# A change to a kernel

A Trainium2 kernel in raw Bass for eight cores. Each change is traced through the code before it is run; then its result is given, and at the end why.

## The inputs

From the reference program:

~~~python
D_MODEL = 1024
BATCH = 8
SEQ = 2048
DEPTH = 2
DEC_BATCH = 128
DEC_SEQ = 4
PAST_LEN = 16384
PAGE_SIZE = 128
EXPAND = 2
D_MIX = EXPAND * D_MODEL
D_A = D_MIX // 2
D_B = D_MIX - D_A
N_HEADS_A = 8
HEAD_DIM_A = D_A // N_HEADS_A
N_HEADS_B = 8
CONV_A_W = 31
CONV_B_W = 3
D_IN = 3 * D_A + 4 * D_B
RMS_EPS = 1e-6
LN_EPS = 1e-5
kernel_name = "hybrid_conformer_shortconv_decode_step"
def setup_inputs(seed: int = 0) -> dict:
    key = jax.random.key(seed)
    ks = jax.random.split(key, 14)
    f32 = jnp.float32
    x_prompt = jax.random.normal(ks[0], (BATCH, SEQ, D_MODEL), f32)
    x_sample = jax.random.normal(ks[1], (DEC_BATCH, DEC_SEQ, D_MODEL), f32)
    state_conv_a = 0.5 * jax.random.normal(ks[2], (DEPTH, DEC_BATCH, CONV_A_W - 1, D_A), f32)
    state_conv_b = 0.5 * jax.random.normal(ks[3], (DEPTH, DEC_BATCH, CONV_B_W - 1, D_B), f32)
    norm_g = 1.0 + 0.02 * jax.random.normal(ks[4], (DEPTH, D_MODEL), f32)
    w_in = jax.random.normal(ks[5], (DEPTH, D_MODEL, D_IN), f32) * D_MODEL ** -0.5
    conv_a_w = jax.random.normal(ks[6], (DEPTH, CONV_A_W, D_A), f32) * CONV_A_W ** -0.5
    conv_a_b = 0.01 * jax.random.normal(ks[7], (DEPTH, D_A), f32)
    ln_a_g = 1.0 + 0.02 * jax.random.normal(ks[8], (DEPTH, D_A), f32)
    ln_a_b = 0.01 * jax.random.normal(ks[9], (DEPTH, D_A), f32)
    conv_b_w = jax.random.normal(ks[10], (DEPTH, CONV_B_W, D_B), f32) * CONV_B_W ** -0.5
    w_out = jax.random.normal(ks[11], (DEPTH, D_MIX, D_MODEL), f32) * D_MIX ** -0.5
    final_g = 1.0 + 0.02 * jax.random.normal(ks[12], (D_MODEL,), f32)
    return {"x_prompt": x_prompt, "x_sample": x_sample,
            "state_conv_a": state_conv_a, "state_conv_b": state_conv_b,
            "norm_g": norm_g, "w_in": w_in, "conv_a_w": conv_a_w, "conv_a_b": conv_a_b,
            "ln_a_g": ln_a_g, "ln_a_b": ln_a_b, "conv_b_w": conv_b_w, "w_out": w_out,
            "final_g": final_g}
~~~

## The kernel

This version passes the check below. Parts that the changes do not touch are left out, as marked.

~~~python
from contextlib import ExitStack
import numpy as np
import concourse.bass as bass
import concourse.mybir as mybir
from concourse.bass_utils import run_bass_kernel_spmd
F32 = mybir.dt.float32
BF16 = mybir.dt.bfloat16
AF = mybir.ActivationFunctionType
ALU = mybir.AluOpType
N_CORES = 8
D = 1024
DEPTH = 2
SEQ = 2048
NS = 16
DS = 4
NSD = NS * DS
T = SEQ + NSD
KC = 8
WA = 31
WB = 3
RMS_EPS = 1e-6
LN_EPS = 1e-5
BLOCKS = [(0, 424), (424, 424), (848, 424), (1272, 424), (1696, 416)]
NB = len(BLOCKS)
BW = 424
NPL = SEQ - BLOCKS[-1][0]
NW = 10
HP = 16
HQ = NPL // 2
QN = SEQ // 2
UQ = HP + QN
UHN = (WA - 1) * NS
USW = NS * (WA - 1 + DS)
NM = 4
NT = 8
RW = BW + 4 * (NM - 1)
NR = 2
NSQ = 4
VHN = (WB - 1) * NS
VSW = NS * (WB - 1 + DS)
A, B = "A", "B"
class Rot:
    def __init__(self, ids):
        self.ids = list(ids)
        self.i = 0
    def next(self):
        v = self.ids[self.i % len(self.ids)]
        self.i += 1
        return v
def weight_order():
    order, at = [], {}
# ... lines 52 to 66 left out
W_ORDER, W_AT = weight_order()
def weight_user():
    user = {}
    for (kind, l, n), i in W_AT.items():
        if kind == A:
            for k, what in enumerate(("gate", "val", "z")):
                user[i + k] = (what, 8 * l + n, NB - 1)
        elif kind == B:
            for k, what in enumerate(("bz", "bg", "bc", "bh")):
                user[i + k] = (what, 8 * l + n, NB - 1)
        else:
            for k in range(4):
                user[i + k] = ("out", 4 * l + n, NB - 1, KC - 1)
    return user
W_USER = weight_user()
def plan():
    out = []
    th, tt, d2, ac, rr, banks = Rot(range(2)), Rot(range(2)), Rot(range(2)), Rot(range(2)), Rot(range(3)), Rot(range(8))
    w = {"loaded": 0, "dead": 0}
    def add(what, *key, at=None):
        out.append((what, key, at))
    def wload(n, gate=None):
        for _ in range(n):
            if w["loaded"] < len(W_ORDER) and w["loaded"] < w["dead"] + NW:
                add("wload", w["loaded"], at=gate)
                w["loaded"] += 1
    def wneed(i):
        wload(i - w["loaded"])
    def squares(n, b):
        for kp in range(4):
            add("sq", n, b, kp)
    def sums(n, b, bank):
        for kp in range(4):
            add("ss", n, b, kp, at=bank)
    def root(n, b):
        add("rr", n, b, at=rr.next())
    def stats(n, b, bank):
        squares(n, b)
        sums(n, b, bank)
        root(n, b)
    def apply(n, b, ks=range(KC)):
        for k in ks:
            add("ha", n, b, k)
    def final(b, ks, split=False):
        for k in ks:
            if split:
                add("fscale", b, k)
                add("fmul", b, k)
            else:
                add("fin", b, k)
            if k % 2:
                add("ystore", b, k // 2)
    def norm(n, b, ks):
        if n < DEPTH:
            apply(n, b, ks)
        else:
            final(b, ks)
    def conv(h, p, bk):
        for half in range(2):
            add("conv", h, p, half, at=bk[half])
        for half in range(2):
            add("cast", h, p, half, at=bk[half])
    bd = {}
    def mean(h, b, bank):
        add("mean", h, b, at=bank)
        add("d2", h, b, at=(bank, d2.next()))
        bd[h, b] = bank
    def var(h, b, bank):
        add("var", h, b, at=bank)
    def rstd(h, b, bank):
        add("rstd", h, b, at=(bank, 2 if b == NB - 1 else b % 2))
    tt_of = {}
    def norm_tt(h, b):
        tt_of[h, b] = tt.next()
        add("tt", h, b, at=(bd[h, b], tt_of[h, b]))
    def silu(h, b):
        add("silu", h, b, at=tt_of[h, b])
    def y(h, b):
        add("y", h, b, at=tt_of[h, b])
    th_of = {}
    def tanh(h, b, bank):
        th_of[h, b] = th.next()
        add("tanh", h, b, at=(bank, th_of[h, b]))
    def glu(h, b, bank):
        add("u", h, b, at=(bank, th_of[h, b]))
        add("copy", h, b)
    def pipe(at, b, cur, prev, prev2):
        tail = cur is None and b == 3
        if at == 0 and tail:
            var(prev, 4, 7)
            rstd(prev, 4, 7)
        if at == 1:
            if b == 3 and prev is not None and not tail:
                var(prev, 4, 7)
            if b == 1 and prev is not None:
                bk = (1, 7) if cur is not None else (6, 7)
                for i in range(2):
                    var(prev, 2 + i, bk[i])
                for i in range(2):
                    rstd(prev, 2 + i, bk[i])
            if b == 4 and cur is not None:
                for i in range(2):
                    var(cur, i, 2 + i)
                for i in range(2):
                    rstd(cur, i, 2 + i)
                if prev is not None:
                    rstd(prev, 4, 7)
            if b == 3 and cur is not None:
                conv(cur, 0, (4, 5))
            if b == 0 and prev is not None:
                conv(prev, 1, (4, 5))
            if b == 2 and prev is not None:
                conv(prev, 2, (6, 7))
            if b == 0 and prev is not None and prev != 0:
                y(prev, 0)
                y(prev, 1)
            if b == 2 and prev is not None:
                y(prev, 2)
                y(prev, 3)
            if b == 4 and cur is None:
                y(prev, 4)
        if at == 2:
            if b == 0 and prev is not None:
                mean(prev, 2, 4)
            if b == 2 and prev is not None:
                mean(prev, 4, 6)
            if b == 3 and cur is not None:
                mean(cur, 0, 4)
            if b == 1 and prev is not None:
                norm_tt(prev, 2)
                norm_tt(prev, 3)
            if b == 4 and cur is not None:
                norm_tt(cur, 0)
                norm_tt(cur, 1)
            if tail:
                norm_tt(prev, 4)
        if at == 3:
            if b == 0 and prev is not None:
                mean(prev, 3, 5)
            if b == 3 and cur is not None:
                mean(cur, 1, 5)
            if b == 0 and prev2 is not None:
                y(prev2, 4)
            if b == 1 and prev is not None:
                silu(prev, 2)
                silu(prev, 3)
            if b == 4 and cur is not None:
                silu(cur, 0)
                silu(cur, 1)
            if tail:
                silu(prev, 4)
    def late_single(b, prev2):
        if b == 0 and prev2 is not None:
            norm_tt(prev2, 4)
            silu(prev2, 4)
    def out_block(o, b, next_bank, hook=None):
        for m in range(KC):
            bk = next_bank()
            add("out", o, b, m, at=bk)
            add("add", o, b, m, at=bk)
            if hook is not None:
                hook(m)
    def samples(h):
        j = h % 8
        w["dead"] += 3
        if j == 7:
            wload(1)
        add("samp", h, 0)
        wload(1 if j == 7 else 2)
        add("samp", h, 1)
        if j < 7:
            add("hista", h + 1)
    step_banks = ((2, 3, 1), (0, 2, 3), (1, 0, 2), (3, 1, 2), (0, 1, 0))
    def first_head():
        wneed(3)
        bk = [((0, 1, 2), (3, 4, 5))[b % 2] for b in range(NB - 1)]
        def gate(b):
            add("gate", 0, b, at=bk[b][0])
        def value_z(b):
            add("val", 0, b, at=bk[b][1])
            add("z", 0, b, at=bk[b][2])
        def evac(b):
            tanh(0, b, bk[b][0])
            glu(0, b, bk[b][1])
            add("sz", 0, b, at=bk[b][2])
        stats(0, 0, 6)
        add("cw_a", 0)
        add("cw_b")
        add("bias", at=7)
        add("cbias", at=7)
        apply(0, 0)
        gate(0)
        stats(0, 1, 7)
        apply(0, 1)
        value_z(0)
        stats(0, 2, 6)
        apply(0, 2)
        gate(1)
        value_z(1)
        evac(0)
        evac(1)
        add("cmat16")
        add("prep", 0)
        stats(0, 3, 7)
        apply(0, 3)
        gate(2)
        value_z(2)
        stats(0, 4, 6)
        evac(2)
        apply(0, 4, range(4))
        gate(3)
        value_z(3)
        add("hista", 0)
        evac(3)
        wload(1, gate=("u", 0, 3))
        sg, sv, sz = step_banks[4]
        conv(0, 0, (6, 7))
        apply(0, 4, range(4, 8))
        add("hist", 0)
        add("gate", 0, 4, at=sg)
        tanh(0, 4, sg)
        mean(0, 0, 6)
        add("val", 0, 4, at=sv)
        glu(0, 4, sv)
        mean(0, 1, 7)
        add("z", 0, 4, at=sz)
        add("sz", 0, 4, at=sz)
        var(0, 0, 4)
        var(0, 1, 5)
        rstd(0, 0, 4)
        rstd(0, 1, 5)
        add("prep", 1)
        samples(0)
    def a_step(h, b, cur, prev, prev2):
        l, j = divmod(h, 8)
        sg, sv, sz = step_banks[b]
        def extra(at):
            if h == 1 and b == 0:
                if at == 0:
                    norm_tt(0, 0)
                    norm_tt(0, 1)
                elif at == 1:
                    silu(0, 0)
                    silu(0, 1)
                elif at == 2:
                    y(0, 0)
                    y(0, 1)
            if h == 8:
                if b < 3 and at == 2:
                    apply(1, b + 2)
                if b == 0 and at == 1:
                    squares(1, 4)
                elif b == 0 and at == 3:
                    sums(1, 4, 6)
                    root(1, 4)
        pipe(0, b, cur, prev, prev2)
        extra(0)
        add("gate", h, b, at=sg)
        tanh(h, b, sg)
        pipe(1, b, cur, prev, prev2)
        late_single(b, prev2)
        extra(1)
        add("val", h, b, at=sv)
        glu(h, b, sv)
        pipe(2, b, cur, prev, prev2)
        extra(2)
        add("z", h, b, at=sz)
        add("sz", h, b, at=sz)
        pipe(3, b, cur, prev, prev2)
        extra(3)
        if b == NB - 1:
            samples(h)
        elif b == 2:
            wload((0, 2, 3, 3, 2, 3, 3, 3)[j], gate=("u", h, 2))
    pend = []
    def taps(h, b, acc):
        add("taps", h, b, at=acc)
    def flush():
        while pend:
            h, b = pend.pop(0)
            acc = ac.next()
            taps(h, b, acc)
            add("yb", h, b, at=acc)
    def b_step(h, b, first, mid=None):
        l, j = divmod(h, 8)
        last = b == NB - 1
        prev = 8 * l + 7
        if first:
            bz, bg, bc, bh = ((2, 3, 0, 1), (0, 1, 2, 3), (0, 1, 2, 3), (2, 3, 0, 1), (0, 1, 2, 3))[b]
            pipe(0, b, None, prev, prev - 1)
        else:
            bz, bg = banks.next(), banks.next()
        add("bz", h, b, at=bz)
        if b == 2:
            add("bhist", h)
        if first:
            pipe(1, b, None, prev, prev - 1)
        add("szb", h, b, at=bz)
        if first:
            late_single(b, prev - 1)
        add("bg", h, b, at=bg)
        add("gbz", h, b, at=bg)
        if first:
            pipe(2, b, None, prev, prev - 1)
        if pend and pend[0][1] % 2:
            flush()
        if not first:
            bc = banks.next()
        slot = th.next()
        add("bc", h, b, at=bc)
        add("cg", h, b, at=(bc, slot))
        if mid is not None:
            mid()
        if not first:
            bh = banks.next()
        add("bh", h, b, at=bh)
        if first:
            pipe(3, b, None, prev, prev - 1)
        add("v", h, b, at=(bh, slot))
        if not first:
            flush()
        pend.append((h, b))
        if last and not first:
            flush()
    add("consts")
    wload(1)
    wload(2, gate=("x", 0, 3))
    add("um")
    wload(2)
    b0_rot = ((2, 3, 6, 7, 0, 1), (0, 1, 4, 5, 6, 7, 2, 3), (0, 1, 4, 5, 2, 3), (2, 3, 4, 5, 0, 1), (0, 1, 4, 5, 6, 7, 2, 3))
    out_rot = ((0, 2, 3, 1), (1, 0, 2, 1, 0, 2, 3, 2), (3, 1, 0, 2), (0, 3, 2, 1), (2, 3, 1, 2, 3, 1, 0, 3))
    for l in range(DEPTH):
        for j in range(8):
            h = 8 * l + j
            if h == 0:
                first_head()
                continue
            prev = h - 1 if j else None
            prev2 = h - 2 if j > 1 else None
            wneed(W_AT[A, l, j] + (7 if j == 4 else 3))
            for b in range(NB):
                a_step(h, b, h, prev, prev2)
                if j == 4 and b >= 1:
                    out_block(4 * l, b - 1, Rot(out_rot[b]).next)
                if j == 5 and b == 0:
                    out_block(4 * l, NB - 1, Rot(out_rot[b]).next)
                    w["dead"] += 4
                if b == 0 and j == 0:
                    add("hista", h)
                if b == 3:
                    add("hist", h)
                    if j + 1 < 8:
                        add("prep", h + 1)
        if l == 0:
            add("histb")
        for j in range(8):
            h = 8 * l + j
            o = {0: 1, 3: 2, 7: 3}.get(j)
            wneed(W_AT[B, l, j] + (8 if o else 4))
            if j == 6 and l + 1 < DEPTH:
                add("prep", 8)
            if l == 0 and j == 1:
                add("cw_a", 1)
            if l == 0 and j in (1, 4):
                add("oacopy", j // 4)
            n = l + 1
            end = n == DEPTH
            def out_norm(b):
                if j == 7 and b == 1:
                    stats(n, 0, banks.next())
                def hook(m):
                    if j != 7 or b == 0:
                        return
                    if b == 1 and m >= 4:
                        norm(n, 0, [2 * m - 8, 2 * m - 7])
                    elif b in (2, 3) and m == 1:
                        stats(n, b - 1, banks.next())
                        if end:
                            final(b - 1, range(4), True)
                    elif b == 4 and m == 0:
                        squares(n, 3)
                        if end:
                            final(2, range(4, KC), True)
                    elif b == 4 and m == 4:
                        sums(n, 3, banks.next())
                        root(n, 3)
                        if end:
                            final(3, range(4), True)
                out_block(4 * l + o, b, banks.next, hook)
                if j == 7 and b == 3 and end:
                    final(1, range(4, KC))
                elif j == 7 and b == 4:
                    norm(n, 3 if end else 1, range(4 if end else 0, KC))
            for b in range(NB):
                if j == 0:
                    b_step(h, b, True)
                    if b == NB - 1:
                        w["dead"] += 4
                    wload(4)
                    out_block(4 * l + o, b, Rot(b0_rot[b]).next)
                    if b == 1:
                        add("astore", l)
                    if b % 2:
                        hp, bp = pend.pop(0)
                        acc = ac.next()
                        taps(hp, bp, acc)
                        add("yb", hp, bp, at=acc)
                    elif b == NB - 1:
                        flush()
                else:
                    b_step(h, b, False, (lambda: out_norm(b - 2)) if o and b >= 2 else None)
                    if b == NB - 1:
                        w["dead"] += 4
                    wload(4)
            if j == 7:
                add("bstore", l)
            if o and j:
                out_norm(NB - 2)
                out_norm(NB - 1)
            if o:
                w["dead"] += 4
    stats(DEPTH, NB - 1, banks.next())
    final(NB - 1, range(KC))
    return out
PLAN = plan()
SIGNALS = {"taps": lambda h, b: 7 if b == NB - 1 else 3, "rr": lambda n, b: 2, "rstd": lambda h, b: 2,
           "samp": lambda h, half: 6,
           "u": lambda h, b: 4 if b == NB - 1 else 1, "v": lambda h, b: 4 if b == NB - 1 else 1}
def counts():
    table, total = {}, {}
    for what, key, _ in PLAN:
        total[what] = total.get(what, 0) + SIGNALS.get(what, lambda *k: 1)(*key)
        table[(what, *key)] = total[what]
    return table
COUNT = counts()
RR_SLOT = {key: at for what, key, at in PLAN if what == "rr"}
RR_BANK = {(key[0], key[1]): at for what, key, at in PLAN if what == "ss"}
D2_SLOT = {key: at[1] for what, key, at in PLAN if what == "d2"}
class Once:
    def __init__(self, engine):
        self.engine = engine
        self.seen = {}
    def wait_ge(self, sem, value):
        if self.seen.get(sem.num, 0) < value:
            self.engine.wait_ge(sem, value)
            self.seen[sem.num] = value
def build_nc():
    nc = bass.Bass("TRN2", target_bir_lowering=False)
    es = ExitStack()
    def din(name, shape, dt=F32):
        return nc.dram_tensor(name, list(shape), dt, kind="ExternalInput").ap()
    def dout(name, shape, dt=F32):
        return nc.dram_tensor(name, list(shape), dt, kind="ExternalOutput").ap()
# ... lines 520 to 536 left out
    def sb(name, shape, dt):
        return es.enter_context(nc.sbuf_tensor(name, list(shape), dt))
# ... lines 539 to 543 left out
    usam = sb("usam", [128, USW], BF16)
    rep = sb("rep", [128, NR, NT, RW], BF16)
    wsl = sb("wsl", [128, NW, 1024], BF16)
    wc = sb("wc", [128, 2, NM * NT, 32], BF16)
# ... lines 548 to 570 left out
    psum = es.enter_context(nc.psum_tensor("ps", [128, 8, 512], F32))
    stage_sem = {what: es.enter_context(nc.semaphore("s_" + what)) for what in dict.fromkeys(s[0] for s in PLAN)}
    def dma_sem(name):
        return es.enter_context(nc.semaphore("d_" + name))
    x_in = [[dma_sem(f"x{b}_{q}") for q in range(4)] for b in range(NB)]
    w_in = [dma_sem(f"w{i}") for i in range(NW)]
    hista_in = [dma_sem(f"hista{i}") for i in range(2)]
    rep_in = [dma_sem(f"rep{i}") for i in range(NR)]
    vecs_in, cmat_in, cwa_in, cwb_in, histb_in, um_in = [dma_sem(n) for n in ("vecs", "cmat", "cwa", "cwb", "histb", "um")]
    y_out = [dma_sem(f"y{q}") for q in range(4)]
    a_out, b_out, copy_out = dma_sem("a_out"), dma_sem("b_out"), dma_sem("copy_out")
    def done(what, *key, less=0):
        return stage_sem[what], COUNT[(what, *key)] - less
    def weight(i):
        return w_in[i % NW], 16 * (i // NW + 1)
    def copied(h, p):
        n = 3 * h + p
        return rep_in[n % NR], 128 * (n // NR + 1)
    def bank(i, n):
        return psum[:, i, 0:n]
    def sz_slot(h, b):
        return b if b < NB - 1 else NB - 1 + h % 2
    def cols(b):
        return BLOCKS[b]
    def bias_of(h):
        return cbias[:, h:h + 1]
    def finals(b):
        return [(f, b, k) for k in range(KC) for f in ("fin", "fmul") if (f, b, k) in COUNT]
    def tensor(e):
        pe = Once(e)
        emptied = {}
        def claim(bk):
            if bk in emptied:
                pe.wait_ge(*done(*emptied[bk]))
        def project(i, l, b, bk, what):
            c0, n = cols(b)
            slot = i % NW
            pe.wait_ge(*weight(i))
            claim(bk)
            for k in range(KC):
                pe.wait_ge(*done("ha", l, b, k))
                mm = e.matmul(bank(bk, n), lhsT=wsl[:, slot, k * 128:(k + 1) * 128], rhs=h_sb[:, k, c0:c0 + n],
                              start=(k == 0), stop=(k == KC - 1))
            mm.then_inc(stage_sem[what], 1)
        for what, key, at in PLAN:
# ... lines 616 to 627 left out
            elif what == "bias":
# ... lines 629 to 632 left out
                emptied[at] = ("cbias",)
            elif what in ("gate", "val", "z"):
                h, b = key
                l, j = divmod(h, 8)
                project(W_AT[A, l, j] + ("gate", "val", "z").index(what), l, b, at, what)
                emptied[at] = ({"gate": "tanh", "val": "u", "z": "sz"}[what], h, b)
            elif what in ("bz", "bg", "bc", "bh"):
                h, b = key
# ... lines 641 to 643 left out
            elif what == "conv":
                h, p, half = key
                n = HQ if p == 2 else BW
                pe.wait_ge(*done("prep", h))
                pe.wait_ge(*copied(h, p))
                claim(at)
                for m in range(NM):
                    for q in range(4):
                        t, off = 4 * half + q, 4 * (NM - 1 - m)
                        mm = e.matmul(psum[32 * q:32 * q + 32, at, 0:n], lhsT=wc[:, h % 2, NM * t + m, :],
                                      rhs=rep[:, (3 * h + p) % NR, t, off:off + n],
                                      start=(m == 0), stop=(m == NM - 1), tile_position=(0, 32 * q), skip_group_check=True)
                mm.then_inc(stage_sem["conv"], 1)
# ... lines 657 to 696 left out
    def scalar(e):
        act = Once(e)
        root_free, th_free, sz_free, d2_free = {}, {}, {}, {}
        for what, key, at in PLAN:
# ... lines 701 to 731 left out
            elif what == "rr":
# ... lines 733 to 740 left out
                root_free[at] = [("ha", n, b, KC - 1)] if n < DEPTH else finals(b)
            elif what == "tanh":
                h, b = key
                bk, slot = at
                n = cols(b)[1]
                act.wait_ge(*done("gate", h, b))
                if slot in th_free:
                    act.wait_ge(*done(*th_free[slot]))
                e.activation(out=th_t[:, slot, 0:n], in_=bank(bk, n), func=AF.Tanh, scale=0.5).then_inc(stage_sem["tanh"], 1)
                th_free[slot] = ("u", h, b)
            elif what == "cg":
# ... lines 752 to 801 left out
    def vector(e):
        dve = Once(e)
        tt_free, acc_free = {}, {}
        for what, key, at in PLAN:
# ... lines 806 to 847 left out
                if h:
                    dve.wait_ge(*done("samp", h - 1, 1))
                e.tensor_scalar_mul(out=usam[:, 0:UHN], in0=hista[:, h % 2, 0:UHN], scalar1=2.0).then_inc(stage_sem["hist"], 1)
            elif what == "u":
                h, b = key
                bk, slot = at
                l, j = divmod(h, 8)
                n = cols(b)[1]
                q0 = HP + BW * (b // 2)
                dve.wait_ge(*done("tanh", h, b))
                dve.wait_ge(*done("val", h, b))
                if h:
                    for p in range(b // 2, min(b // 2 + 2, 3)):
                        dve.wait_ge(*copied(h - 1, p))
                if b < NB - 1:
                    e.scalar_tensor_tensor(out=ubuf[:, b % 2, q0:q0 + n], in0=th_t[:, slot, 0:n], scalar=1.0, in1=bank(bk, n),
                                           op0=ALU.add, op1=ALU.mult).then_inc(stage_sem["u"], 1)
                    continue
                hw = (WA - 1) // 2
                e.scalar_tensor_tensor(out=ubuf[:, :, q0:q0 + HQ], in0=th_t[:, slot, 0:NPL].rearrange("r (p q) -> r p q", p=2), scalar=1.0,
                                       in1=bank(bk, NPL).rearrange("r (p q) -> r p q", p=2),
                                       op0=ALU.add, op1=ALU.mult).then_inc(stage_sem["u"], 1)
                if h:
                    dve.wait_ge(*done("samp", h - 1, 1))
                e.scalar_tensor_tensor(out=usam[:, UHN:USW], in0=th_t[:, slot, NPL:n], scalar=1.0, in1=psum[:, bk, NPL:n],
                                       op0=ALU.add, op1=ALU.mult).then_inc(stage_sem["u"], 1)
                if l:
                    dve.wait_ge(b_out, 32 * l)
                e.scalar_tensor_tensor(out=oa_t[:, j, 0:hw], in0=th_t[:, slot, HQ - hw:HQ], scalar=1.0, in1=psum[:, bk, HQ - hw:HQ],
                                       op0=ALU.add, op1=ALU.mult).then_inc(stage_sem["u"], 1)
                e.scalar_tensor_tensor(out=oa_t[:, j, hw:], in0=th_t[:, slot, NPL - hw:n], scalar=1.0, in1=psum[:, bk, NPL - hw:n],
                                       op0=ALU.add, op1=ALU.mult).then_inc(stage_sem["u"], 1)
            elif what == "cast":
                h, p, half = key
                n = HQ if p == 2 else BW
                dve.wait_ge(*done("conv", h, p, half))
                if p:
                    dve.wait_ge(*done("mean", h, 2 * p - 1))
                elif h:
                    dve.wait_ge(*done("mean", h - 1, NB - 1))
                e.tensor_copy(cb[:, half, 0:n], bank(at, n)).then_inc(stage_sem["cast"], 1)
            elif what == "tt":
                h, b = key
                bk, slot = at
                n = cols(b)[1]
                dve.wait_ge(*done("cbias"))
                dve.wait_ge(*done("rstd", h, b))
                if slot in tt_free:
                    dve.wait_ge(*done(*tt_free[slot]))
                rs = 2 if b == NB - 1 else b % 2
                e.scalar_tensor_tensor(out=tt_t[:, slot, 0:n], in0=bank(bk, n), scalar=bias_of(h), in1=rstd_t[:, rs, 0:n],
                                       op0=ALU.add, op1=ALU.mult).then_inc(stage_sem["tt"], 1)
                tt_free[slot] = ("y", h, b)
            elif what == "y":
                h, b = key
                l, j = divmod(h, 8)
                c0, n = cols(b)
                dve.wait_ge(*done("silu", h, b))
                dve.wait_ge(*done("sz", h, b))
                o = 4 * l + j // 4
                if o:
                    dve.wait_ge(*done("out", o - 1, b, KC - 1))
                e.tensor_tensor(out=y_sb[:, j % 4, c0:c0 + n], in0=tt_t[:, at, 0:n], in1=sz_t[:, sz_slot(h, b), 0:n],
                                op=ALU.mult).then_inc(stage_sem["y"], 1)
            elif what == "add":
                o, b, m = key
                c0, n = cols(b)
                dve.wait_ge(*done("out", o, b, m))
                e.tensor_tensor(out=x_sb[:, m, c0:c0 + n], in0=x_sb[:, m, c0:c0 + n], in1=bank(at, n), op=ALU.add).then_inc(stage_sem["add"], 1)
            elif what == "astore":
                l, = key
                dve.wait_ge(*done("u", 8 * l + 7, NB - 1))
                e.tensor_scalar_mul(out=oa_t[:], in0=oa_t[:], scalar1=0.5).then_inc(stage_sem["astore"], 1)
            elif what == "bhist":
                h, = key
                dve.wait_ge(histb_in, 16)
                if h:
                    dve.wait_ge(*done("taps", h - 1, NB - 1))
                e.tensor_copy(vsam[:, 0:VHN], histb[:, h // 8, h % 8, :]).then_inc(stage_sem["bhist"], 1)
            elif what == "gbz":
                h, b = key
                n = cols(b)[1]
                slot = sz_slot(h, b)
                dve.wait_ge(*done("bg", h, b))
                dve.wait_ge(*done("szb", h, b))
                e.tensor_tensor(out=sz_t[:, slot, 0:n], in0=bank(at, n), in1=sz_t[:, slot, 0:n], op=ALU.mult).then_inc(stage_sem["gbz"], 1)
            elif what == "v":
                h, b = key
                bk, slot = at
                l, j = divmod(h, 8)
                n = cols(b)[1]
                q0 = HP + BW * (b // 2)
                dve.wait_ge(*done("bh", h, b))
                dve.wait_ge(*done("cg", h, b))
                if j == 0:
                    for p in range(b // 2, min(b // 2 + 2, 3)):
                        dve.wait_ge(*copied(8 * l + 7, p))
                if b < NB - 1:
                    e.tensor_tensor(out=ubuf[:, b % 2, q0:q0 + n], in0=bank(bk, n), in1=th_t[:, slot, 0:n], op=ALU.mult).then_inc(stage_sem["v"], 1)
                    continue
                e.tensor_tensor(out=ubuf[:, :, q0:q0 + HQ], in0=bank(bk, NPL).rearrange("r (p q) -> r p q", p=2),
                                in1=th_t[:, slot, 0:NPL].rearrange("r (p q) -> r p q", p=2), op=ALU.mult).then_inc(stage_sem["v"], 1)
                e.tensor_tensor(out=vsam[:, VHN:], in0=psum[:, bk, NPL:n], in1=th_t[:, slot, NPL:n], op=ALU.mult).then_inc(stage_sem["v"], 1)
                dve.wait_ge(a_out, 32 * (l + 1))
                e.tensor_tensor(out=ob_t[:, j, 0:1], in0=psum[:, bk, HQ - 1:HQ], in1=th_t[:, slot, HQ - 1:HQ], op=ALU.mult).then_inc(stage_sem["v"], 1)
                e.tensor_tensor(out=ob_t[:, j, 1:], in0=psum[:, bk, NPL - 1:n], in1=th_t[:, slot, NPL - 1:n], op=ALU.mult).then_inc(stage_sem["v"], 1)
            elif what == "taps":
                h, b = key
                l, j = divmod(h, 8)
                n = cols(b)[1]
                q0 = HP + BW * (b // 2)
                ac = acc[:, at, :]
                def tap(out, v, k, step):
                    wcol = cw_b[:, l, j, k:k + 1]
                    if k == 0:
                        ins = e.tensor_scalar_mul(out=out, in0=v, scalar1=wcol)
                    else:
                        dve.wait_ge(*done("taps", h, b, less=SIGNALS["taps"](h, b) - step))
                        ins = e.scalar_tensor_tensor(out=out, in0=v, scalar=wcol, in1=out, op0=ALU.mult, op1=ALU.add)
                    ins.then_inc(stage_sem["taps"], 1)
                dve.wait_ge(cwb_in, 16)
                if at in acc_free:
                    dve.wait_ge(*done(*acc_free[at]))
                acc_free[at] = ("yb", h, b)
                dve.wait_ge(*done("v", h, b, less=3 if b == NB - 1 else 0))
                if b == NB - 1:
                    a3 = ac[:, 0:NPL].rearrange("r (p q) -> r p q", p=2)
                    tap(a3, ubuf[:, :, q0 - 1:q0 - 1 + HQ], 0, 0)
                    tap(a3, ubuf[:, :, q0:q0 + HQ], 2, 1)
                    tap(ac[:, 0:HQ], ubuf[:, 1, q0 - 1:q0 - 1 + HQ], 1, 2)
                    tap(ac[:, HQ:NPL], ubuf[:, 0, q0:q0 + HQ], 1, 3)
                    dve.wait_ge(*done("v", h, b, less=2))
                    dve.wait_ge(*done("bhist", h))
                    for k in range(WB):
                        tap(ac[:, NPL:n], vsam[:, NS * k:NS * k + NSD], k, 4 + k)
                else:
                    p = b % 2
                    o1 = q0 if p else q0 - 1
                    if p == 0:
                        dve.wait_ge(*done("v", h, b + 1))
                    tap(ac[:, 0:n], ubuf[:, p, q0 - 1:q0 - 1 + n], 0, 0)
                    tap(ac[:, 0:n], ubuf[:, 1 - p, o1:o1 + n], 1, 1)
                    tap(ac[:, 0:n], ubuf[:, p, q0:q0 + n], 2, 2)
            elif what == "yb":
                h, b = key
                l, j = divmod(h, 8)
                c0, n = cols(b)
                dve.wait_ge(*done("taps", h, b))
                dve.wait_ge(*done("gbz", h, b))
                dve.wait_ge(*done("out", 4 * l + 1 + j // 4, b, KC - 1))
                e.tensor_tensor(out=y_sb[:, j % 4, c0:c0 + n], in0=acc[:, at, 0:n], in1=sz_t[:, sz_slot(h, b), 0:n],
                                op=ALU.mult).then_inc(stage_sem["yb"], 1)
    def gpsimd(e):
        pool = Once(e)
        for what, key, at in PLAN:
            if what == "wload":
                i, = key
                where, l, c = W_ORDER[i]
                if at is not None and at[0] == "x":
                    pool.wait_ge(x_in[at[1]][at[2]], 16)
                elif at is not None:
                    pool.wait_ge(*done(*at))
                if i >= NW:
                    pool.wait_ge(*done(*W_USER[i - NW]))
                e.dma_start(out=wsl[:, i % NW, :], in_=(w_in_r if where == "in" else w_out_r)[l, c]).then_inc(w_in[i % NW], 16)
            elif what == "um":
                pool.wait_ge(x_in[NB - 1][3], 16)
                e.dma_start(out=um[:], in_=um_d).then_inc(um_in, 16)
            elif what == "samp":
                h, half = key
                t0 = 32 * half
                u = usam[:, t0:t0 + 32]
                if half == 0:
                    pool.wait_ge(hista_in[h % 2], 16 * (h // 2 + 1))
                    pool.wait_ge(*done("hist", h))
                    pool.wait_ge(*done("u", h, NB - 1, less=2))
                    if h % 8 == 0:
                        pool.wait_ge(*done("ss", h // 8, NB - 1, 3))
                if half or h:
                    pool.wait_ge(*done("samp", h - 1 + half, 1 - half))
                e.tensor_tensor(
                    out=prod[:, :, :], in0=bass.AP(u.tensor, u.offset, [list(u.ap[0]), [NS, WA], [1, 32]]),
                    in1=hista[:, h % 2, UHN:UHN + WA].unsqueeze(2).broadcast_to([128, WA, 32]), op=ALU.mult).then_inc(stage_sem["samp"], 1)
                n = WA
                step = 1
                while n > 2:
                    m = (n + 1) // 2
                    pool.wait_ge(*done("samp", h, half, less=6 - step))
                    e.tensor_tensor(out=prod[:, 0:n - m, :], in0=prod[:, 0:n - m, :], in1=prod[:, m:n, :], op=ALU.add).then_inc(stage_sem["samp"], 1)
                    n = m
                    step += 1
                pool.wait_ge(*done("samp", h, half, less=1))
                if h and half == 0:
                    pool.wait_ge(*done("mean", h - 1, NB - 1))
                e.tensor_tensor(out=cbs[:, t0:t0 + 32], in0=prod[:, 0, :], in1=prod[:, 1, :], op=ALU.add).then_inc(stage_sem["samp"], 1)
            elif what == "fmul":
                b, k = key
                c0, n = cols(b)
                pool.wait_ge(*done("fscale", b, k))
                pool.wait_ge(*done("rr", DEPTH, b))
                slot = RR_SLOT[DEPTH, b]
                e.tensor_tensor(out=x_sb[:, k, c0:c0 + n], in0=x_sb[:, k, c0:c0 + n], in1=rstd_t[:, slot, 0:n], op=ALU.mult).then_inc(stage_sem["fmul"], 1)
    def sync(e):
        sp = Once(e)
        for b, (c0, n) in enumerate(BLOCKS):
            for q in range(4):
                e.dma_start(out=x_sb[:, 2 * q:2 * q + 2, c0:c0 + n], in_=xT[:, 2 * q:2 * q + 2, c0:c0 + n]).then_inc(x_in[b][q], 16)
        for what, key, at in PLAN:
            if what == "copy":
                h, b = key
                p, last = b // 2, b == NB - 1
                rn = (HQ if last else BW) + 4 * (NM - 1)
                q0 = BW * p
                slot = (3 * h + p) % NR
                sp.wait_ge(*done("u", h, b, less=3 if last else 0))
                if b % 2 == 0 and 3 * h + p >= NR:
                    hp, pp = divmod(3 * h + p - NR, 3)
                    sp.wait_ge(*done("conv", hp, pp, 1))
                for i in ((0, 1) if last else (b % 2,)):
                    for sh in range(4):
                        off = HP - 15 + q0 + sh
                        r0 = 64 * i + 16 * sh
                        e.dma_start(out=rep[r0:r0 + 16, slot, :, 0:rn], in_=ubuf[:, i, off:off + rn]).then_inc(rep_in[slot], 16)
            elif what == "hista":
                h, = key
                if h > 1:
                    sp.wait_ge(*done("samp", h - 2, 1))
                e.dma_start(out=hista[:, h % 2, :], in_=hist_a_d[:, h // 8, h % 8]).then_inc(hista_in[h % 2], 16)
            elif what == "astore":
                l, = key
                sp.wait_ge(*done("astore", l))
                e.dma_start(out=oa_p[:, l], in_=oa_t[:, :, 0:WA - 1]).then_inc(a_out, 16)
                e.dma_start(out=oa_new[:, l], in_=oa_t[:, :, WA - 1:]).then_inc(a_out, 16)
            elif what == "bstore":
                l, = key
                sp.wait_ge(*done("v", 8 * l + 7, NB - 1))
                e.dma_start(out=ob_p[:, l], in_=ob_t[:, :, 0:WB - 1]).then_inc(b_out, 16)
                e.dma_start(out=ob_new[:, l], in_=ob_t[:, :, WB - 1:]).then_inc(b_out, 16)
            elif what == "ystore":
                b, q = key
                c0, n = cols(b)
                for k in (2 * q, 2 * q + 1):
                    sp.wait_ge(*done("fmul" if ("fmul", b, k) in COUNT else "fin", b, k))
                e.dma_start(out=y_fm[:, 2 * q:2 * q + 2, c0:c0 + n], in_=x_sb[:, 2 * q:2 * q + 2, c0:c0 + n]).then_inc(y_out[q], 16)
        for q in range(4):
            sp.wait_ge(y_out[q], 16 * NB)
        sp.wait_ge(a_out, 32 * DEPTH)
        sp.wait_ge(b_out, 32 * DEPTH)
        sp.wait_ge(copy_out, 16 * DEPTH)
    block = es.enter_context(nc.Block())
    block.tensor(tensor)
    block.scalar(scalar)
    block.vector(vector)
    block.gpsimd(gpsimd)
    block.sync(sync)
    es.close()
    return nc
_NC_CACHE = {}
def _get_nc():
    if "nc" not in _NC_CACHE:
        _NC_CACHE["nc"] = build_nc()
    return _NC_CACHE["nc"]
def _prep_shared(norm_g, w_in, conv_a_w, conv_a_b, ln_a_g, ln_a_b, conv_b_w, w_out, final_g):
    f = np.float32
    w_in_r = np.ascontiguousarray(
        np.asarray(w_in, f).reshape(DEPTH, KC, 128, 56, 128).transpose(0, 3, 2, 1, 4)).reshape(DEPTH, 56, 128, 1024)
    w_out_r = np.ascontiguousarray(np.asarray(w_out, f).reshape(DEPTH, 16, 128, 1024))
    wa = np.asarray(conv_a_w, f).reshape(DEPTH, WA, 8, 16, NT)
    cw_a = np.zeros((2, 4, 16, DEPTH, 8, NT, NM, 2), f)
    for i in range(2):
        for sh in range(4):
            for m in range(NM):
                for p in range(2):
                    lag = 2 * (4 * m + 3 - sh) + p - i
                    if 0 <= lag < WA:
                        cw_a[i, sh, :, :, :, :, m, p] = wa[:, WA - 1 - lag].transpose(2, 0, 1, 3)
    cw_a = cw_a.reshape(128, DEPTH, 8, 2 * NM * NT)
    um = np.zeros((4, 16, 2, 2, 2, 128), f)
    eye = np.eye(128, dtype=f) - f(1.0 / 128)
    for h in range(2):
        for p in range(2):
            um[:, :, p, h, p, :] = eye.reshape(16, 2, 4, 128)[:, h].transpose(1, 0, 2)
    um = um.reshape(128, 4, 128)
    cw_b = np.ascontiguousarray(np.asarray(conv_b_w, f).reshape(DEPTH, WB, 8, 128).transpose(3, 0, 2, 1))
    def pv(v):
        return np.asarray(v, f).reshape(-1, 8, 128).transpose(2, 0, 1).reshape(128, -1)
    vecs = np.ascontiguousarray(np.concatenate(
        [pv(norm_g), pv(conv_a_b), pv(ln_a_g), pv(ln_a_b), pv(np.asarray(final_g, f)[None])], axis=1))
    cmat = np.zeros((128, 160), f)
    cmat[:, 0:128] = np.eye(128, dtype=f) - f(1.0 / 128)
    cmat[:, 128:160] = 0.5 * np.tile(np.repeat(np.eye(16, dtype=f), 2, axis=1), (8, 1))
    return dict(w_in_r=w_in_r, w_out_r=w_out_r, cw_a=cw_a, cw_b=cw_b, vecs=vecs, cmat=cmat, um=um)
def _token_order():
    order = []
    for b in range(0, NB, 2):
        c0 = BLOCKS[b][0]
        c1 = c0 + 2 * BW if b + 1 < NB else SEQ
        order += list(range(c0, c1, 2)) + list(range(c0 + 1, c1, 2))
    return np.asarray(order + list(range(SEQ, T)))
def kernel(x_prompt, x_sample, state_conv_a, state_conv_b, norm_g, w_in, conv_a_w, conv_a_b,
           ln_a_g, ln_a_b, conv_b_w, w_out, final_g):
    f = np.float32
    nc = _get_nc()
    shared = _prep_shared(norm_g, w_in, conv_a_w, conv_a_b, ln_a_g, ln_a_b, conv_b_w, w_out, final_g)
    x_prompt = np.asarray(x_prompt, f)
    x_sample = np.asarray(x_sample, f)
    state_conv_a = np.asarray(state_conv_a, f)
    state_conv_b = np.asarray(state_conv_b, f)
    in_maps = []
    order = _token_order()
    for c in range(N_CORES):
        xs = x_sample[NS * c:NS * (c + 1)].transpose(1, 0, 2).reshape(NS * DS, D)
        xt = np.concatenate([x_prompt[c], xs], axis=0)[order]
        xT = np.ascontiguousarray(xt.reshape(T, KC, 128).transpose(2, 1, 0))
        sa = state_conv_a[:, NS * c:NS * (c + 1)]
        sbb = state_conv_b[:, NS * c:NS * (c + 1)]
        hist_a = np.concatenate([
            sa.reshape(DEPTH, NS, WA - 1, 8, 128).transpose(4, 0, 3, 2, 1).reshape(128, DEPTH, 8, (WA - 1) * NS),
            np.asarray(conv_a_w, f).reshape(DEPTH, WA, 8, 128).transpose(3, 0, 2, 1)], axis=3)
        hist_b = np.ascontiguousarray(sbb.reshape(DEPTH, NS, WB - 1, 8, 128).transpose(4, 0, 3, 2, 1)).reshape(128, DEPTH, 8, (WB - 1) * NS)
        m = dict(shared)
# ... lines 1169 to 1195 left out
~~~

## The check

Each version is built for the chip and then run in the instruction-level simulator with its race detector on. The run must end, and the outputs must be finite and agree with the reference within bounds. A version can fail by a data race, a semaphore race, a deadlock, NaN or inf, wrong values, a read of memory that it has not written, or a refusal by the build. The simulator fills memory that was never written with NaN and refuses most reads of bytes that still belong to an earlier tile. The race detector takes semaphore waits and drains, with what follows from them, as order. Queue order serves between TensorE's matmuls and transposes, except in the row-tile case below; on another engine it does not order a compute instruction's write after an earlier compute instruction's read, whatever the distance. It also counts as data races, when nothing orders them, two engines on one PSUM bank and 32-partition quadrant, reads included; two matmuls from different row tiles of one tiling mode into one bank and quadrant; and two Pool instructions in which different Q7 cores both read or both write the same 16 partitions, the cores being counted from each operand's start partition. A wait on an engine's compute instruction covers its earlier compute instructions. Most reads of SBUF or PSUM bytes last written under another tensor's name are refused, padding included.

## Change 1, to the kernel above

~~~diff
--- before.py
+++ after.py
@@ -228,11 +228,12 @@
                 hook(m)
     def samples(h):
         j = h % 8
+        if h % 8:
+            wload(3, gate=("copied", h, 3))
         w["dead"] += 3
-        if j == 7:
-            wload(1)
         add("samp", h, 0)
-        wload(1 if j == 7 else 2)
+        if h % 8 in (0, 7):
+            wload(2)
         add("samp", h, 1)
         if j < 7:
             add("hista", h + 1)
@@ -337,7 +338,7 @@
         if b == NB - 1:
             samples(h)
         elif b == 2:
-            wload((0, 2, 3, 3, 2, 3, 3, 3)[j], gate=("u", h, 2))
+            wload(2, gate=("copied", h, 1))
     pend = []
     def taps(h, b, acc):
         add("taps", h, b, at=acc)
@@ -1005,6 +1006,9 @@
                 where, l, c = W_ORDER[i]
                 if at is not None and at[0] == "x":
                     pool.wait_ge(x_in[at[1]][at[2]], 16)
+                elif at is not None and at[0] == "copied":
+                    n = 3 * at[1] + at[2] // 2
+                    pool.wait_ge(rep_in[n % NR], 128 * (n // NR) + 80)
                 elif at is not None:
                     pool.wait_ge(*done(*at))
                 if i >= NW:
~~~

### Trace

1. Hunks.
 - `samples`: for h%8≠0 it puts `wload(3, gate=("copied", h, 3))` ahead of `w["dead"] += 3`. The j==7 `wload(1)` goes, and `wload(2)` remains only for h%8 in (0, 7).
 - `a_step` at b==2: the per-j counts gated by `("u", h, 2)` become `wload(2, gate=("copied", h, 1))`.
 - `gpsimd`, wload branch: a new Pool wait, `rep_in[n % NR]` at `128 * (n // NR) + 80`, with n = 3h + b//2. It touches `rep_in`, `w_in` and `wsl`. No tile, bank or operand changes.

2. Can weights now be missing, or a slot be overwritten early? `wload` keeps `w["loaded"] < w["dead"] + NW`, and each load with i ≥ 10 still waits `done(*W_USER[i - NW])`. Loading before `dead += 3` only tightens the cap. `wneed` still tops up each head: 3 or 7 weights are needed against a window of 10. At j=5 the requirement is 3+4+3 = 10 past the first weight of j=4, while dead is 3 past it, so the cap is 13. `wsl` stays protected by the W_USER wait, and `project` waits `weight(i)`, the full 16·(i//10+1). Closed.

3. Does the new gate create a cycle? At b=2 of head h the gate names copies (h,0) and (h,1), already in the plan.
 - Copy (h,0) has n = 3h and waits conv of n−2 = 3(h−1)+1, that is conv(h−1,1), which `pipe(1)` emits at b=0 before `glu`.
 - Copy (h,2) waits conv(h−1,2), emitted at b=2 before that step's `glu`.
 - For the gate in `samples`, copies (h,2) and (h,3) precede b=4.

 SP's other wait, `samp` (h−2,1) for hista, lies earlier in Pool's order. Every wait points backwards in the plan, so no cycle appears.

4. Is the key understood wherever it is used? `at[0] == "copied"` is tested before the generic `done(*at)`, so no COUNT lookup for "copied" is made. h=1, b=2: n=3, slot 1, value 128·1+80 = 208. In `samples(1)`: n=4, slot 0, 128·2+80 = 336. h=15: n=45, slot 1, 128·22+80 = 2896, then n=46, slot 0, 128·23+80 = 3024. Values rise per semaphore, so `Once` suppresses only repeated waits.

5. What feeds that count? `copy` for b<4 runs `for i in (b % 2,)` and `for sh in range(4)`: four DMAs, each `.then_inc(rep_in[slot], 16)`, so 64. Copies b=0 and b=1 share p=0 and therefore one slot: 64+64 = 128. The last block gives 8·16 = 128. So each group n contributes 128, and `copied` waits exactly `128 * (n // NR + 1)`, where all eight DMAs have landed.

6. Are earlier groups settled at the base value? Group n starts only after conv of n−2, and `conv` waits `copied` of that group. So slot 1 at h=1 holds 128 before group 3 adds anything. The base is sound.

7. Can different increments meet +80? For h=1, slot 1 must go from 128 to 208, five DMAs' worth. SP issues four for b=0 after `u(1,0)` and four for b=1 after `u(1,1)`; between the two fours it waits on `u` only, never on `rep_in`. All eight can be in flight. 208 may be four from b=0 plus any one of sh 0..3 of b=1, or three and two, or partial engine counts from several. The Trainium skill's DMA page states that completion is not FIFO per issuing engine and that two in-flight DMAs sharing a semaphore make an intermediate threshold ambiguous. The wait at 208 thus has no determined set of increments behind it.

8. Does anything later order these increments with the Pool wait? Tensor's `copied` wait at 256 is on another engine and orders nothing before Pool's wait. No Pool instruction ahead of it waits for b=1's individual DMAs. The same shape recurs at 336 and for every later head. This is a wait that different increments can satisfy.

9. Does it damage data? `wload` neither reads `rep` nor writes `ubuf`; its protection comes from W_USER. The gate only paces the load, so no values change and no data race arises.

10. Remaining place: `prod`, `hista` and `cbs` waits in the samp branch are untouched. `wload` merely sits before the first `samp`, and waits on copies that need `u(h,2)` and `u(h,3)`, earlier than the `u(h,4)` that samp needs. Closed.

11. Forecast: memory ordering and progress hold, but the +80 threshold falls in the middle of eight unordered DMA completions on one semaphore, on every schedule from head 1 on. The race detector should report a semaphore race first. The remaining doubt is whether it credits order to DMAs of one queue.

Verdict before the run: it fails with a semaphore race (chance of passing: 12 in 100).

### Result

The version failed with a semaphore race.

~~~text
SemaphoreRace: Pool (I-14688) waits for semaphore $186 d_rep1 >= 208, which can be met by SP (I-15461) (incremented it to 80), SP (I-15462) (incremented it to 96), SP (I-15463) (incremented it to 112), SP (I-15464) (incremented it to 128), SP (I-15478) (incremented it to 144), SP (I-15479) (incremented it to 160), SP (I-15480) (incremented it to 176), SP (I-15481) (incremented it to 192), SP (I-15483) (incremented it to 208) and also by SP (I-15461) (incremented it to 80), SP (I-15462) (incremented it to 96), SP (I-15463) (incremented it to 112), SP (I-15464) (incremented it to 128), SP (I-15481) (incremented it to 192), SP (I-15483) (incremented it to 208), SP (I-15484) (incremented it to 224), SP (I-15485) (incremented it to 240), SP (I-15486) (incremented it to 256): on hardware the wait may pass after either.
~~~

## Trying a fix

Step 7: Pool's 208 on `d_rep1` is its h=1 gate. I-15478 to I-15481 are copy (1,0), I-15483 to I-15486 copy (1,1); the second set skips the first three. The gate needs the group's full count, 256, from `copied`; `samples` shares that line.

~~~diff
--- before.py
+++ after.py
@@ -1008,6 +1008,5 @@
                     pool.wait_ge(x_in[at[1]][at[2]], 16)
                 elif at is not None and at[0] == "copied":
-                    n = 3 * at[1] + at[2] // 2
-                    pool.wait_ge(rep_in[n % NR], 128 * (n // NR) + 80)
+                    pool.wait_ge(*copied(at[1], at[2] // 2))
                 elif at is not None:
                     pool.wait_ge(*done(*at))
~~~

At 128 per group the wait needs all eight DMAs. Group n+2 adds to the same semaphore only after `conv` of group n, which waited for that same count, so its increments are ordered after the counted ones. The remaining copies of each pair are issued without needing Pool's later work, so no cycle appears. The remaining risk is a hidden fault in the changed weight counts, whose order is partly left out; the cap and `W_USER` make that small. Chance of passing: 93 in 100.

The patched version passed the check.

The run confirms that Pool's waits at 128 per group pass the check, and with them the changed weight counts as a whole; no hunk was tested alone, and the patched version was not run on a chip. The patch cures the fault for the check. It gives up only the early point: Pool now waits for all eight DMAs of a group instead of five. Both gates use the mended line, so no other place is left.

## Why change 1 failed

The checker's rule, shown in the message, is that a wait may not be met by different increments. The Trainium skill's DMA page supports it: completion is not FIFO per issuing engine. Before the change no wait stopped inside a group: Tensor and Vector waited on `rep_in` through `copied`, at the full total. Of the Pool loads that the change edits, those at b=2 waited on `u`, and those in `samples` had no gate.

A chip may pass the wait at either set, but the code shows no harm: the gated load writes only `wsl`, whose reuse is held by `pool.wait_ge(*done(*W_USER[i - NW]))`, and reads nothing of `rep`. Not run.

On a chip. Only the checker objects to this; by the code and the pages no harm to the result on a chip follows (not run).

The trace in hindsight. The forecast was right, and by the reported cause. Step 7 decided it. Step 4's 208, 336, 2896 and 3024 recount correctly, as do step 5's 64 and 128.

Step 3 has one false phrase, "SP's other wait, `samp` (h−2,1) for hista": `sync` also waits on `u`, on `astore`, on `v` for `bstore`, on `fmul` or `fin` for `ystore`, and finally on the output semaphores. Its places for conv(h−1,1) and conv(h−1,2) do not hold at h=8, where `prev` is None: conv(7,1) and conv(7,2) come earlier, from the `pipe` calls of layer 0's first B head. No cycle follows, and the patched version ran to its end.

Step 1's "`wload(2)` remains" is false for j=7, where the second call was `wload(1)` and becomes 2. Step 2's "3 or 7 weights" holds for the A heads only: a B head's `wneed` asks for 4 or 8, still inside the window of 10. Step 2's j=5 count rests on `weight_order`, which is left out. The result settles step 11's doubt for this wait: the detector gave no order to the completions of these copies of one queue.

To carry over. When a wait is added on a semaphore that several in-flight DMAs share, check that every increment its threshold leaves out is ordered after the wait, or after the increments that the threshold counts, even if the wait only paces other work. For DMAs in flight together that means counting all of them.
